# A change to a kernel

A Trainium2 kernel in raw Bass. Each change is traced through the code before it is run; then its result is given, and at the end why.

## The inputs

From the reference program:

~~~python
D_MODEL = 1024
BATCH = 1
SEQ = 512
DEPTH = 2
CHUNK = 64
N_MIXERS = 2
N_LAYERS_A = (DEPTH + 1) // 2
N_LAYERS_B = DEPTH // 2
EPS = 1e-6
DN_HEADS = 8
DN_DK = 128
DN_DV = 128
DN_CONV = 4
DN_QK = DN_HEADS * DN_DK
DN_V = DN_HEADS * DN_DV
DN_CONV_DIM = 2 * DN_QK + DN_V
DN_IN = DN_CONV_DIM + DN_V + 2 * DN_HEADS
SW_HEADS = 16
SW_KV_HEADS = 4
SW_HEAD_DIM = 64
SW_GROUPS = SW_HEADS // SW_KV_HEADS
SW_WINDOW = 128
SW_WINDOW_CHUNKS = SW_WINDOW // CHUNK
SW_IN = (SW_HEADS + 2 * SW_KV_HEADS) * SW_HEAD_DIM
ROPE_THETA = 10000.0
D_FF = 4 * D_MODEL
PLE_DIM = 256
kernel_name = "hybrid_deltanet_swa_sink_encoder"
_drawn_inputs = setup_inputs
def setup_inputs(seed: int = 0) -> dict:
    key = jax.random.key(seed)
    ks = jax.random.split(key, 24)
    f32 = jnp.float32
    nrm = lambda k, shape, scale: jax.random.normal(k, shape, f32) * scale
    return {
        "x": nrm(ks[0], (BATCH, SEQ, D_MODEL), 1.0),
        "p": nrm(ks[1], (DEPTH, BATCH, SEQ, PLE_DIM), 1.0),
        "positions": jax.random.randint(ks[2], (BATCH, 1), 0, 4096, jnp.int32)
                     + jnp.arange(SEQ, dtype=jnp.int32)[None, :],
        "norm_mix": 1.0 + nrm(ks[3], (DEPTH, D_MODEL), 0.02),
        "norm_mlp": 1.0 + nrm(ks[4], (DEPTH, D_MODEL), 0.02),
        "norm_ple": 1.0 + nrm(ks[5], (DEPTH, D_MODEL), 0.02),
        "norm_final": 1.0 + nrm(ks[6], (D_MODEL,), 0.02),
        "dn_w_in": nrm(ks[7], (N_LAYERS_A, D_MODEL, DN_IN), D_MODEL ** -0.5),
        "dn_conv_w": nrm(ks[8], (N_LAYERS_A, DN_CONV, DN_CONV_DIM), DN_CONV ** -0.5),
        "dn_a_log": jnp.log(jax.random.uniform(ks[9], (N_LAYERS_A, DN_HEADS), f32, 1.0, 16.0)),
        "dn_dt_bias": 1.0 + nrm(ks[10], (N_LAYERS_A, DN_HEADS), 0.1),
        "dn_norm_w": 1.0 + nrm(ks[11], (N_LAYERS_A, DN_DV), 0.02),
        "dn_w_out": nrm(ks[12], (N_LAYERS_A, DN_V, D_MODEL), DN_V ** -0.5),
        "sw_w_in": nrm(ks[13], (N_LAYERS_B, D_MODEL, SW_IN), D_MODEL ** -0.5),
        "sw_b_in": nrm(ks[14], (N_LAYERS_B, SW_IN), 0.02),
        "sw_sinks": nrm(ks[15], (N_LAYERS_B, SW_HEADS), 0.5),
        "sw_w_out": nrm(ks[16], (N_LAYERS_B, SW_HEADS * SW_HEAD_DIM, D_MODEL), (SW_HEADS * SW_HEAD_DIM) ** -0.5),
        "sw_b_out": nrm(ks[17], (N_LAYERS_B, D_MODEL), 0.02),
        "mlp_w_up": nrm(ks[18], (DEPTH, D_MODEL, D_FF), D_MODEL ** -0.5),
        "mlp_w_down": nrm(ks[19], (DEPTH, D_FF, D_MODEL), D_FF ** -0.5),
        "ple_w_proj": nrm(ks[20], (DEPTH, PLE_DIM, D_MODEL), PLE_DIM ** -0.5),
        "ple_w_gate": nrm(ks[21], (DEPTH, D_MODEL, D_MODEL), D_MODEL ** -0.5),
    }
def setup_inputs(seed=0):
    import zlib
    import numpy as np
    out = dict(_drawn_inputs(seed))
    spreads = {}
    factors = {'norm_mix': 3.163,
     'norm_mlp': 2.704,
     'norm_ple': 64.0,
     'norm_final': 7.349,
     'dn_dt_bias': 43.844,
     'dn_norm_w': 5.718,
     'sw_b_in': 13.629,
     'sw_sinks': 64.0,
     'sw_b_out': 39.712,
     'dn_a_log': 5.94}
    for name, (base, spread) in spreads.items():
        noise = np.random.default_rng([zlib.crc32(name.encode()), seed]).standard_normal(out[name].shape)
        drawn = base * np.exp(spread * noise) if base else spread * noise
        out[name] = __import__('jax').numpy.asarray(drawn.astype(out[name].dtype))
    for name, factor in factors.items():
        out[name] = (out[name] * factor).astype(out[name].dtype)
    return out
~~~

## The kernel

This version passes the check below. Parts that the changes do not touch are left out, as marked.

~~~python
import math
from contextlib import ExitStack
import numpy as np
import concourse.bass as bass
from concourse import mybir
F32 = mybir.dt.float32
F32R = mybir.dt.float32r
I32 = mybir.dt.int32
ALU = mybir.AluOpType
ACT = mybir.ActivationFunctionType
AX = mybir.AxisListType.X
P = 128
D = 1024
S = 512
KT = D // P
NT = S // P
CH = 64
EPS = 1e-6
HEADS_A = 8
CONV = 4
GATE_COLS = 2 * HEADS_A
EARLY = HEADS_A - 2
# ... lines 23 to 34 left out
def hybrid_trunk(nc, x, p, positions, norm_mix, norm_mlp, norm_ple, norm_final,
# ... lines 36 to 39 left out
    with ctx:
        def sb(name, shape, dt=F32):
            return ctx.enter_context(nc.sbuf_tensor(name, shape, dt))
        def sem(name):
            return ctx.enter_context(nc.semaphore(name))
        hT = sb("hT", [P, KT, S])
        aH, aL = sb("aH", [P, KT, S], F32R), sb("aL", [P, KT, S], F32R)
        bH, bL = sb("bH", [P, KT, S], F32R), sb("bL", [P, KT, S], F32R)
        wRaw = sb("wRaw", [P, 2, PW])
        wH, wL = sb("wH", [P, 2, PW], F32R), sb("wL", [P, 2, PW], F32R)
        psum = ctx.enter_context(nc.psum_tensor("psum", [P, 8, S], F32))
        bank = [psum[:, i, :] for i in range(8)]
        ropeC, ropeS = sb("ropeC", [P, S]), sb("ropeS", [P, S])
        ident = sb("ident", [P, P])
        ones = sb("ones", [P, P])
        rBC = sb("rBC", [P, S])
# ... lines 56 to 58 left out
        sqT = sb("sqT", [P, 2, S])
        sqSum = sb("sqSum", [P, S])
        def rng(i):
            return slice(i * P, (i + 1) * P)
# ... lines 63 to 78 left out
        N_DNOUT = N_DN + 2 * HEADS_A
# ... lines 80 to 98 left out
        def prep_hi(act, n, slot, extra=0):
# ... lines 100 to 104 left out
            last = [nc.scalar.copy(o, r) for o, r in zip(panel_parts(wH, slot, n, True), panel_parts(wRaw, slot, n, False))][-1]
            last.then_inc(panel_hi, 1)
        def prep_lo(dve, n, slot, half=None):
# ... lines 108 to 110 left out
            last = [nc.vector.tensor_tensor(o, r, h_.bitcast(F32), ALU.subtract)
# ... lines 112 to 115 left out
        def product(o, wh, wl, xh, xl, first, last):
            nc.tensor.matmul(o, wh, xh, start=first, stop=False)
# ... lines 118 to 120 left out
        R_BOUT = CONV * 3 * HEADS_A
# ... lines 122 to 128 left out
        def sbd(name, shape, dt=F32):
            return dn_mem.enter_context(nc.sbuf_tensor(name, shape, dt))
        work = sbd("work", [P, 10, S])
        xTok = [work[:, 2 * t:2 * t + 2, :].rearrange("p a b -> p (a b)") for t in range(NT)]
# ... lines 133 to 142 left out
        maskIncl = sbd("maskIncl", [P, P])
        maskLow = sbd("maskLow", [P, P])
        LEVELS = [16, 32, 64]
        maskLev = sbd("maskLev", [P, len(LEVELS), P])
        plusHalf = sbd("plusHalf", [P, NT])
        gw = sbd("gw", [P, KT, GATE_COLS])
        gwH, gwL = sbd("gwH", [P, KT, GATE_COLS], F32R), sbd("gwL", [P, KT, GATE_COLS], F32R)
        convW = colsB[:, 0:CONV * 3 * HEADS_A].rearrange("p (c k) -> p c k", c=CONV)
        aLog = sbd("aLog", [P, HEADS_A])
        dtB = sbd("dtB", [P, HEADS_A])
        rowsA, rowsB = sbd("rowsA", [P, P]), sbd("rowsB", [P, P])
# ... lines 154 to 161 left out
        def consts_sp(sp):
# ... lines 163 to 170 left out
            sp.dma_start(aLog[:], dn_a_log[0:1, :].to_broadcast([P, HEADS_A])).then_inc(const_in, 16)
            sp.dma_start(dtB[:], dn_dt_bias[0:1, :].to_broadcast([P, HEADS_A])).then_inc(const_in, 16)
# ... lines 173 to 183 left out
            sp.dma_start(sinks[:].rearrange("p g j -> p (g j)"), sw_sinks[0:1, :].to_broadcast([P, KVH * GRP])).then_inc(late_in, 16)
            sp.dma_start(vBias[:], sw_b_in[0:1, D + KVH * HD:].to_broadcast([P, KVH * HD])).then_inc(late_in, 16)
        N_CONST = 16 * (7 + 1 + 3)
        N_LATE = 16 * (2 + 2 * GRP + 2 + 2)
        posI = sbd("posI", [P, NT], I32)
        posF = sbd("posF", [P, NT])
        freq = sbd("freq", [P, HALF])
        ang = sbd("ang", [P, 2, NT, HALF])
        turn = sbd("turn", [P, 2, NT, HALF])
        trig = sbd("trig", [P, 2, NT, P])
# ... lines 194 to 198 left out
        def rope_dve(dve):
# ... lines 200 to 204 left out
            for s_ in range(2):
                v.tensor_tensor(ang[:, s_], posF[:].unsqueeze(2).to_broadcast([P, NT, HALF]),
                                freq[:].unsqueeze(1).to_broadcast([P, NT, HALF]), ALU.mult)
# ... lines 208 to 214 left out
            v.tensor_scalar(turn[:], turn[:], big, None, ALU.subtract)
# ... lines 216 to 227 left out
        def rope_act2(act):
            act.wait_ge(trig_done, 1)
            nc.scalar.copy(ropeC[:], bank[6])
            nc.scalar.copy(ropeS[:], bank[7]).then_inc(rope_ok, 1)
        def rope_pe(pe):
            pe.wait_ge(ident_ok, 1)
            pe.wait_ge(trig_ok, 1)
            for s_ in range(2):
                for t in range(NT):
                    last = nc.tensor.transpose(bank[6 + s_][:, rng(t)], trig[:, s_, t, :], ident[:])
# ... lines 238 to 241 left out
        lowBlk = sbd("lowBlk", [P, B16 * (B16 + 1)])
        blk = sbd("blk", [P, 2, B16 * (B16 + 1)])
        terms = sbd("terms", [P, NB * BROW // P])
        half = sbd("half", [P, (B16 // 2) ** 2])
        lowD = nc.dram_tensor("low_blocks", [NB, BROW], F32, kind="Internal")
        invD = nc.dram_tensor("inv_blocks", [2, NB, BROW], F32, kind="Internal")
# ... lines 248 to 255 left out
        def consts_pool(pool):
# ... lines 257 to 261 left out
            g.memset(ident[:], 1.0)
# ... lines 263 to 266 left out
            keep(ident[:], 0, [[-1, P]], 1)
            keep(ident[:], 0, [[1, P]], -1)
# ... lines 269 to 272 left out
            for m in (maskIncl, maskLow, maskLev):
# ... lines 274 to 277 left out
            keep(maskIncl[:], 0, [[1, P]], -1)
            keep(maskLow[:], -1, [[-1, P]], 1)
# ... lines 280 to 293 left out
        ssq = sbd("ssq", [P, NT])
        xScaled = sbd("xScaled", [P, NT, D])
# ... lines 296 to 312 left out
        def first_tr_pe(pe):
            pe.wait_ge(ident_ok, 1)
            for k in range(KT):
# ... lines 316 to 318 left out
                for t in range(NT):
                    if k == 0:
                        pe.wait_ge(x_in[t], 16)
                    last = nc.tensor.transpose(bank[b][:, rng(t)], xTok[t][:, rng(k)], ident[:])
                last.then_inc(x_tr, 1)
            pe.wait_ge(const_in, N_CONST)
            nc.tensor.transpose(bank[4][:, 0:P], rowsA[:], ident[:]).then_inc(cols_done, 1)
            pe.wait_ge(x_scaled, NT - 1)
            pe.wait_ge(x_last, 1)
            for k in range(KT):
# ... lines 329 to 333 left out
                for t in range(NT):
                    last = nc.tensor.transpose(bank[b][:, rng(t)], xScaled[:, t, rng(k)], ident[:])
                last.then_inc(x_tr, 1)
        def first_tr_act(act):
            act.wait_ge(cols_done, 1)
            nc.scalar.copy(colsA[:], bank[4][:, 0:R_NORMW + 1]).then_inc(cols_ok, 1)
# ... lines 340 to 347 left out
        def first_tr_dve(dve):
            dve.wait_ge(cols_ok, 1)
            for k in range(KT):
                dve.wait_ge(x_hi, k + 1)
                nc.vector.scalar_tensor_tensor(out=aL[:, k, :], in0=bank[XB[k % 4]], scalar=gains[:, 0, k:k + 1],
                                               in1=aH[:, k, :].bitcast(F32), op0=ALU.mult, op1=ALU.subtract).then_inc(x_lo, 1)
        G_, B_, NEG_, EG_, ED_, EL_ = range(6)
        gate = sbd("gate", [P, HEADS_A, 6, NT])
        hc = sbd("hc", [P, 2, 6, NT])
        gt = sbd("gt", [P, 8, HEADS_A, NT])
        gw_hi = sem("gw_hi")
        gw_lo = sem("gw_lo")
        gate_raw = sem("gate_raw")
        gate_e = sem("gate_e")
        gate_v = sem("gate_v")
# ... lines 363 to 368 stand in the diff
            act.wait_ge(const_in, N_CONST)
            nc.scalar.copy(gwH[:], gw[:]).then_inc(gw_hi, 1)
        def gates_act2(act):
            act.wait_ge(gateT_done, 1)
            nc.scalar.copy(kHatT[0:GATE_COLS, :], bank[4][0:GATE_COLS, :]).then_inc(gateT_ok, 1)
            prep_hi(act, 1, 1)
            act.wait_ge(cols_done, 2)
            nc.scalar.copy(colsB[:], bank[7][:, 0:R_BK + 2]).then_inc(cols_ok, 1)
            act.drain()
            act.wait_ge(gate_v, 1)
            nc.scalar.activation(gt[:, 1], gt[:, 0], ACT.Abs).then_inc(gate_e, 1)
            nc.scalar.activation(gt[:, 7, :, 0], aLog[:], ACT.Exp)
            act.drain()
            nc.scalar.activation(gt[:, 2], gt[:, 1], ACT.Exp, scale=-1.0)
# ... lines 383 to 390 stand in the diff
            v.tensor_tensor(gwL[:], gw[:], gwH[:].bitcast(F32), ALU.subtract).then_inc(gw_lo, 1)
        def gates_dve2(dve):
            v = nc.vector
            dve.wait_ge(gate_raw, 1)
            dve.wait_ge(const_in, N_CONST)
            v.tensor_tensor(gt[:, 0], logits[:, :, HEADS_A:].rearrange("p t h -> p h t"),
                            dtB[:].unsqueeze(2).to_broadcast([P, HEADS_A, NT]), ALU.add).then_inc(gate_v, 1)
            v.tensor_copy(gt[:, 3], logits[:, :, 0:HEADS_A].rearrange("p t h -> p h t")).then_inc(gate_v, 1)
            dve.wait_ge(gate_e, 2)
# ... lines 400 to 417 left out
            v.scalar_tensor_tensor(out=gate[:, :, G_, :], in0=gt[:, 4], scalar=-1.0,
                                   in1=gt[:, 7, :, 0:1].to_broadcast([P, HEADS_A, NT]), op0=ALU.mult, op1=ALU.mult)
            v.tensor_scalar(gate[:, :, B_, :], gt[:, 3], 1.0, 0.5, ALU.add, ALU.mult)
            dve.drain()
            v.tensor_copy(gt[:, 5], gate[:, :, G_, :]).then_inc(gate_v, 1)
# ... lines 423 to 428 left out
        def gates_pe2(pe):
            pe.wait_ge(rope_ok, 1)
            pe.wait_ge(late_in, N_LATE)
            nc.tensor.transpose(bank[7][:, 0:P], rowsB[:], ident[:]).then_inc(cols_done, 1)
            pe.wait_ge(gateT_ok, 1)
            for t in range(NT):
                last = nc.tensor.transpose(logits[:, t, :], kHatT[0:GATE_COLS, rng(t)], ident[0:GATE_COLS, 0:GATE_COLS])
            last.then_inc(gate_raw, 1)
        def gates_pe3(pe):
# ... lines 438 to 440 left out
            for i, m in enumerate((maskIncl[:], maskLow[:], ones[:])):
                last = nc.tensor.matmul(cums[:, i].rearrange("p h t -> p (h t)"), m, g, start=True, stop=True)
            last.then_inc(gate_cum, 1)
        def t4(buf):
            return buf.rearrange("p (t c) -> p t c", t=NT)
        vF, tanhT = work[:, 2, :], work[:, 3, :]
        qF, kF = [work[:, 0, :], sqT[:, 0, :]], [work[:, 1, :], sqT[:, 1, :]]
        gA, decT, lowT, decC = (t4(work[:, i, :]) for i in range(4, 8))
        attT = [t4(work[:, 8 + i, :]) for i in range(2)]
        sq2 = xScaled[:, 0, :].rearrange("p (a b) -> p a b", a=2)
        inv, decM = t4(xScaled[:, 1, 0:S]), t4(xScaled[:, 1, S:])
        invT, tMask = t4(xScaled[:, 2, 0:S]), t4(xScaled[:, 2, S:])
        solT = [t4(xScaled[:, 3, i * S:(i + 1) * S]) for i in range(2)]
        taps = sbd("taps", [P, CONV, S])
        kDec = [trig[:, i] for i in range(2)]
        vSc = sbd("vSc", [P, 2, NT, P])
        kHatT = sbd("kHatT", [P, S])
        rT, vNew = sbd("rT", [P, P]), sbd("vNew", [P, P])
        state = sbd("state", [P, P])
        oTok = sbd("oTok", [P, NT, P])
        yF = sbd("yF", [P, S])
        oSq = t4(yF[:])
        gNext = sbd("gNext", [P, NT])
        st8 = sbd("st8", [P, 3, NT])
        rq = sbd("rq", [P, 2, NT])
        kc = sbd("kc", [P, 2, NT])
        cK = sbd("cK", [P, 2, NT])
        os4 = sbd("os4", [P, 4, NT])
# ... lines 469 to 472 left out
        tanh_ok = sem("tanh_ok")
        feat_ok = sem("feat_ok")
        nrm = sbd("nrm", [P, 2, NT])
        ss_ok = sem("ss_ok")
        qtr_done = sem("qtr_done")
        g_ok = sem("g_ok")
        gA_ok = sem("gA_ok")
# ... lines 480 to 486 stand in the diff
        kk_done = sem("kk_done")
        kq_done = sem("kq_done")
        att_ok = sem("att_ok")
        ktr_done = sem("ktr_done")
        kd_ok = sem("kd_ok")
        xtr_done = sem("xtr_done")
        xtr_ok = sem("xtr_ok")
# ... lines 494 to 517 left out
        def bc(col):
            return col.unsqueeze(2).to_broadcast([P, NT, P])
        def bm(mask):
            return mask.unsqueeze(1).to_broadcast([P, NT, P])
        def load_dn(sp, h, j):
            for i in range(2):
                dst = wRaw[:, j, i * D:(i + 1) * D].rearrange("p (k n) -> p k n", k=KT)
                sp.dma_start(dst, dn_in_v[:, :, bass.ds(h * P + (2 * j + i) * D, P)]).then_inc(panel_in[j], PANEL_INC // 2)
        def load_panel(sp, h, j):
            sp.wait_ge(panel_lo, 2 * h + j - 1)
            load_dn(sp, h, j)
        def whole(d):
# ... lines 530 to 541 stand in the diff
            sp.wait_ge(blk_out, 32 * a + 32)
            for w, dst in enumerate((inv, invT)):
                sp.dma_start(dst, whole(invD.ap())[:, w]).then_inc(blk_in, 16)
        def dn_sp(sp):
# ... lines 546 to 553 stand in the diff
                load_panel(sp, a + 2, 1)
                load_panel(sp, a + 3, 0)
            blocks_sp(sp, HEADS_A - 3)
            load_panel(sp, HEADS_A - 1, 1)
            dn_out_load(sp, 0)
# ... lines 559 to 565 stand in the diff
            n = N_DNOUT + m
            sp.wait_ge(panel_lo, n - 1)
            dst = wRaw[:, n % 2, 0:EARLY * 256].rearrange("p (k n) -> p k n", k=EARLY)
            v = dn_w_out[0][0:EARLY * P, 256 * m:256 * m + 256].rearrange("(k p) n -> p k n", p=P)
            for q in range(2):
                ks = slice(q * EARLY // 2, (q + 1) * EARLY // 2)
                sp.dma_start(dst[:, ks, :], v[:, ks, :]).then_inc(panel_in[n % 2], PANEL_INC // 2)
        def dn_last_load(sp):
# ... lines 574 to 578 left out
        UNITS = 4 * KT
        OUT_UNITS = KT * EARLY
        BX, BY, BZ = 2, 3, 4
        BW, BS, BO = 5, 6, 7
        def project_pe(pe, h, u0, u1, first=False):
            for u in range(u0, u1):
                b, k = u // KT, u % KT
                if u % (2 * KT) == 0:
                    pe.wait_ge(panel_lo, 2 * h + b // 2 + 1)
                if k == 0 and (b >= 2 or not first):
                    if b == 1:
                        pe.wait_ge(feat_ok, 4 * h - 1)
                    else:
                        pe.wait_ge(taps_ok, 3 * h + (0, 0, 1, 2)[b])
                c = (b % 2) * D + k * P
                last = product(bank[b % 2], wH[:, b // 2, c:c + P], wL[:, b // 2, c:c + P],
                               aH[:, k, :], aL[:, k, :], k == 0, k == KT - 1)
                if k == KT - 1:
                    last.then_inc(tile_done, 1)
        def out_early_pe(pe, u0, u1):
            for u in range(u0, u1):
                m, k = u // EARLY, u % EARLY
                n = N_DNOUT + m // 2
                if k == 0:
                    if m % 2 == 0:
                        pe.wait_ge(panel_lo, n + 1)
                    if m == 0:
                        pe.wait_ge(taps_ok, 3 * HEADS_A)
                    elif m == 1:
                        pe.wait_ge(feat_ok, 4 * HEADS_A - 1)
# ... lines 609 to 619 left out
        def taps_act(act, h, b, first=False):
            act.wait_ge(tile_done, 4 * h + b + 1)
            if b or not first:
                act.wait_ge(feat_ok, 4 * h + b)
            for c in range(CONV):
                last = nc.scalar.activation(taps[:, c, c:S], bank[b % 2][:, 0:S - c], ACT.Copy,
                                            scale=convW[:, CONV - 1 - c, bass.ds(b * HEADS_A + h, 1)])
            last.then_inc(taps_ok, 1)
        def taps_pool(pool, h, b):
            g = nc.gpsimd
            pool.wait_ge(taps_ok, 3 * h + b + 1)
            g.tensor_tensor(taps[:, 0, 1:], taps[:, 0, 1:], taps[:, 1, 1:], ALU.add)
            g.tensor_tensor(taps[:, 2, 3:], taps[:, 2, 3:], taps[:, 3, 3:], ALU.add)
            pool.drain()
            g.tensor_tensor(taps[:, 0, 2:], taps[:, 0, 2:], taps[:, 2, 2:], ALU.add).then_inc(conv_ok, 1)
        def tanh_act(act, h, b):
            act.wait_ge(conv_ok, 3 * h + b + 1)
            if b == 2:
                act.wait_ge(feat_ok, 4 * h + 3)
            nc.scalar.activation(tanhT, taps[:, 0, :], ACT.Tanh, scale=0.5).then_inc(tanh_ok, 1)
# ... lines 640 to 648 left out
        def feat_tr(pe, h, c, s):
            pe.wait_ge(feat_ok, 4 * h + c + 1)
            f, done = ((qF[s], qtr_done), (kF[s], ktr_done))[c]
            per_tile(lambda t: nc.tensor.transpose(bank[(BO, BW)[c]][:, rng(t)], f[:, rng(t)], ident[:])).then_inc(done, 1)
        def squares_act(act, h, c):
            act.wait_ge((qtr_done, ktr_done)[c], h + 1)
            per_tile(lambda t: nc.scalar.activation(sq2[:, c, rng(t)], bank[(BO, BW)[c]][:, rng(t)], ACT.Square,
                                                    accum_out=nrm[:, c, t:t + 1])).then_inc(ss_ok, 1)
        def z_act(act, h):
            act.wait_ge(tile_done, 4 * h + 4)
            act.wait_ge(feat_ok, 4 * h + 2)
            nc.scalar.activation(tanhT, bank[1], ACT.Tanh, scale=0.5).then_inc(tanh_ok, 1)
        def z_dve(dve, h, slot):
# ... lines 662 to 671 stand in the diff
            return last
        VTR = 1
        def dn_step_pe(pe, b, a, p, s, out0=None):
            done = [0 if out0 is None else out0]
            def fill(n):
                if p is not None:
                    n = min(n, UNITS - done[0])
                    project_pe(pe, p, done[0], done[0] + n)
# ... lines 680 to 684 left out
            def walk(n):
# ... lines 686 to 692 left out
                nc.tensor.matmul(bank[BW][:, 0:P], kF[s][:, rng(n)], state[:], start=True, stop=True)
                nc.tensor.matmul(bank[BW][:, P:2 * P], qF[s][:, rng(n)], state[:], start=True, stop=True).then_inc(ws_done, 1)
# ... lines 695 to 705 left out
            def update(n):
                if b is None:
                    return
                pe.wait_ge(vn_ok, 4 * b + n + 1)
                if n == 0:
                    pe.wait_ge(kd_ok, b + 1)
                    pe.wait_ge(att_ok, b + 1)
                else:
                    pe.wait_ge(o_ok, 4 * b + n)
# ... lines 715 to 723 stand in the diff
            def gram_kq():
                per_tile(lambda t: nc.tensor.matmul(bank[BX][:, rng(t)], kF[a_][:, rng(t)], qF[a_][:, rng(t)],
                                                    start=True, stop=True)).then_inc(kq_done, 1)
            def queries_tr():
                if p is None:
                    return
                if b is not None:
# ... lines 731 to 741 left out
            def lower(i):
# ... lines 743 to 746 left out
                per_tile(lambda t: nc.tensor.matmul(bank[BY][:, rng(t)], lowT[:, t, :], inv[:, t, :],
                                                    start=True, stop=True)).then_inc(t_done, 1)
            def corner(i):
# ... lines 750 to 754 left out
                if i < NL - 1:
                    per_tile(lambda t: nc.tensor.matmul(bank[BX][:, rng(t)], invT[:, t, :], tMask[:, t, :],
                                                        start=True, stop=True)).then_inc(p_done, 1)
                else:
                    per_tile(lambda t: nc.tensor.matmul(bank[BX][:, rng(t)], tMask[:, t, :], invT[:, t, :],
                                                        start=True, stop=True)).then_inc(p_done, 1)
            def inv_tr(i):
# ... lines 762 to 764 left out
                per_tile(lambda t: nc.tensor.transpose(bank[BZ][:, rng(t)], inv[:, t, :], ident[:])).then_inc(xtr_done, 1)
            def values_tr():
                pe.wait_ge(feat_ok, 4 * a + 4)
                per_tile(lambda t: nc.tensor.transpose(bank[BZ][:, rng(t)], vF[:, rng(t)], ident[:])).then_inc(vtr_done, 1)
            def out_tr():
# ... lines 770 to 772 left out
                per_tile(lambda t: nc.tensor.transpose(bank[BS][:, rng(t)], oTok[:, t, :], ident[:])).then_inc(otr_done, 1)
            if a is None:
                solve(0)
                fill(1)
                for n in range(NT):
                    if n:
                        walk(n)
                        fill(1)
                        solve(n)
                        fill(1)
                    update(n)
                    fill(1)
# ... lines 785 to 792 stand in the diff
            if b is not None:
                gram_kk()
            update(0)
            fill(2)
            walk(1)
            gram_kq()
            fill(1)
            solve(1)
# ... lines 801 to 832 left out
            fill(UNITS if p is not None else 1)
            return done[0]
        def dn_step_act(act, b, a, p, s, n):
            c_ = nc.scalar
            def q_part(n):
# ... lines 838 to 840 left out
                c_.activation(oTok[:, n, :], bank[BW][:, P:2 * P], ACT.Copy, scale=hc[:, s, EG_, n:n + 1]).then_inc(oq_ok, 1)
            def tail(part):
                if b is None:
                    return
                if part == 0:
                    act.wait_ge(o_ok, 4 * b + 4)
                    c_.activation(oSq, oTok[:], ACT.Square).then_inc(osq_ok, 1)
                else:
                    act.wait_ge(y_ok, b + 1)
                    c_.copy(bH[:, b, :], yF[:]).then_inc(yh_ok, 1)
            def inverse(i):
                act.wait_ge(xtr_done, (NL - 1) * a + i + 1)
                c_.copy(invT, t4(bank[BZ])).then_inc(xtr_ok, 1)
            if a is None:
                for i in range(1, NT):
                    q_part(i)
                prep_hi(act, n, n % 2)
# ... lines 858 to 865 stand in the diff
            tanh_act(act, a, 2)
            if p is not None:
                taps_act(act, p, 0)
            q_part(2)
            if p is not None:
                tanh_act(act, p, 0)
            q_part(3)
            if p is not None:
                taps_act(act, p, 1)
            tail(0)
            prep_hi(act, n + 1, 0)
            if p is not None:
                tanh_act(act, p, 1)
            inverse(0)
            if p is not None:
                taps_act(act, p, 2)
# ... lines 882 to 888 left out
        def dn_step_dve(dve, b, a, p, s, n, reused):
# ... lines 890 to 903 left out
            def advance(n):
                if b is None:
                    return
                if n < NT - 1:
# ... lines 908 to 910 left out
                    else:
                        stt(out=state[:], in0=state[:], scalar=hc[:, s, EL_, n:n + 1], in1=bank[BS][:, 0:P],
# ... lines 913 to 919 left out
            def tail(part):
# ... lines 921 to 930 left out
                elif part == 1:
# ... lines 932 to 935 left out
                    tt(oTok[:], oTok[:], bc(os4[:, 3, :]), ALU.mult).then_inc(on_ok, 1)
# ... lines 937 to 939 left out
                else:
                    dve.wait_ge(yh_ok, b + 1)
                    tt(bL[:, b, :], yF[:], bH[:, b, :].bitcast(F32), ALU.subtract).then_inc(yl_ok, 1)
            def masked(i):
                dve.wait_ge(t_done, NL * a + i + 1)
                tt(tMask, t4(bank[BY]), bm(maskLev[:, i, :]), ALU.mult).then_inc(t_ok, 1)
            def grown(i):
                dve.wait_ge(p_done, NL * a + i + 1)
                src, dst = (inv, inv) if i < NL - 1 else (invT, solT[a_])
                tt(dst, src, t4(bank[BX]), ALU.add).then_inc(x_ok, 1)
# ... lines 950 to 974 left out
            def blocks_inverse(m):
# ... lines 976 to 979 left out
                first, corner, second = corners(xt, m)
                for left, right, out_ in ((low, first, hf), (second.rearrange("p q c i -> p q i c"), hf, corner)):
                    if m == 2:
                        for i in range(m):
                            tt(tm[:, :, :, i], left[:, :, i].unsqueeze(2).to_broadcast([NB, nq, m, m]), right, ALU.mult)
                    else:
                        for q in range(nq):
                            tt(tm[:, q], left[:, q].unsqueeze(1).to_broadcast([NB, m, m, m]),
                               right[:, q].unsqueeze(2).to_broadcast([NB, m, m, m]), ALU.mult)
# ... lines 989 to 994 left out
            v.tensor_copy(hc[:, a_], gate[:, a])
# ... lines 996 to 1003 left out
            tt(kDec[a_], t4(bank[BW]), bc(hc[:, a_, ED_, :]), ALU.mult).then_inc(kd_ok, 1)
            dve.wait_ge(decC_ok, a + 1)
            dve.wait_ge(kk_done, a + 1)
            stt(out=work[:, 6, :], in0=bank[BZ], scalar=-1.0, in1=work[:, 7, :], op0=ALU.mult, op1=ALU.mult).then_inc(low_ok, 1)
# ... lines 1008 to 1013 left out
            if p is not None:
                g_next_dve(dve, p)
# ... lines 1016 to 1031 left out
            tt(attT[a_], t4(bank[BX]), decM, ALU.mult).then_inc(att_ok, 1)
# ... lines 1033 to 1052 left out
            tt(vSc[:, a_], t4(bank[BZ]), bc(kc[:, 1, :]), ALU.mult).then_inc(vs_tok, 1)
# ... lines 1054 to 1065 left out
        def dn_step_pool(pool, b, a, p, s):
            g = nc.gpsimd
            pool.wait_ge(c_ok, a + 1)
            pool.wait_ge(dec_ok, a + 1)
            g.tensor_tensor(decC, decT, bc(cK[:, 1 - s, :]), ALU.mult).then_inc(decC_ok, 1)
            g.tensor_tensor(decM, decT, bm(maskIncl[:]), ALU.mult).then_inc(decM_ok, 1)
            g.tensor_tensor(kc[:, 1, :], st8[:, 2, :], plusHalf[:], ALU.pow).then_inc(vs_ok, 1)
            g.tensor_tensor(rq[:, 1 - s, :], st8[:, 0, :], minusHalf[:, 0:NT], ALU.pow)
            if p is not None:
                taps_pool(pool, p, 0)
                gA_pool(pool, p)
                taps_pool(pool, p, 1)
            if b is not None:
                os_pool(pool, b)
            if p is not None:
                taps_pool(pool, p, 2)
        def os_pool(pool, b):
            pool.wait_ge(os_ok, b + 1)
            nc.gpsimd.tensor_tensor(os4[:, 2, :], os4[:, 0, :], minusHalf[:, 0:NT], ALU.pow).then_inc(or_ok, 1)
        PAIRS = (HEADS_A - 2) // 2
        def dn_pe(pe):
            project_pe(pe, 0, 0, 4, first=True)
# ... lines 1088 to 1094 stand in the diff
            feat_tr(pe, 0, 1, 0)
            dn_step_pe(pe, None, 0, 1, 1)
            with pe.Fori(0, PAIRS) as i:
                dn_step_pe(pe, 2 * i, 2 * i + 1, 2 * i + 2, 0)
                dn_step_pe(pe, 2 * i + 1, 2 * i + 2, 2 * i + 3, 1)
# ... lines 1100 to 1108 stand in the diff
                squares_act(act, 0, c)
            prep_hi(act, 2, 0)
            dn_step_act(act, None, 0, 1, 1, 3)
            with act.Fori(0, PAIRS) as i:
                dn_step_act(act, 2 * i, 2 * i + 1, 2 * i + 2, 0, 4 * i + 5)
                dn_step_act(act, 2 * i + 1, 2 * i + 2, 2 * i + 3, 1, 4 * i + 7)
            dn_step_act(act, HEADS_A - 2, HEADS_A - 1, None, 0, N_DNOUT + 1)
            dn_step_act(act, HEADS_A - 1, None, None, 1, N_DNOUT + 4)
        def dn_dve(dve):
            for b in range(2):
                silu_dve(dve, 0, b, 0, False)
            dve.wait_ge(gate_e, 3)
            nc.vector.tensor_scalar(gate[:, :, NEG_, :], gate[:, :, EG_, :], -1.0, None, ALU.mult)
            prep_lo(dve, 2, 0)
            dve.drain()
            dn_step_dve(dve, None, 0, 1, 1, 3, False)
            with dve.Fori(0, PAIRS) as i:
                dn_step_dve(dve, 2 * i, 2 * i + 1, 2 * i + 2, 0, 4 * i + 5, True)
                dn_step_dve(dve, 2 * i + 1, 2 * i + 2, 2 * i + 3, 1, 4 * i + 7, True)
            dn_step_dve(dve, HEADS_A - 2, HEADS_A - 1, None, 0, N_DNOUT + 1, True)
            dn_step_dve(dve, HEADS_A - 1, None, None, 1, N_DNOUT + 4, True)
        def dn_pool(pool):
            taps_pool(pool, 0, 0)
            gA_pool(pool, 0)
            taps_pool(pool, 0, 1)
            taps_pool(pool, 0, 2)
            dn_step_pool(pool, None, 0, 1, 1)
            with pool.Fori(0, PAIRS) as i:
                dn_step_pool(pool, 2 * i, 2 * i + 1, 2 * i + 2, 0)
                dn_step_pool(pool, 2 * i + 1, 2 * i + 2, 2 * i + 3, 1)
            dn_step_pool(pool, HEADS_A - 2, HEADS_A - 1, None, 0)
            os_pool(pool, HEADS_A - 1)
        dn_mem.close()
        acc = sb("acc", [P, KT, S])
        pleT = sb("pleT", [P, KT, S])
        mlp_mem = ExitStack()
# ... lines 1145 to 1148 left out
        pH, pL = sbm("pH", [P, 2, S], F32R), sbm("pL", [P, 2, S], F32R)
        hid = sbm("hid", [P, 2, S])
        hid2 = sbm("hid2", [P, 2, S])
        rSq = sbm("rSq", [P, S])
        diag = sbm("diag", [P, NT, P])
        gA2, gB2 = sbm("gA2", [P, 2, S]), sbm("gB2", [P, 2, S])
# ... lines 1155 to 1188 left out
        def next_dve(dve, u, m):
# ... lines 1190 to 1192 left out
            nc.vector.scalar_tensor_tensor(out=NEXT[u][1][:, m, :], in0=hT[:, m, :], scalar=gains[:, u + 1, m:m + 1],
                                           in1=NEXT[u][0][:, m, :].bitcast(F32), op0=ALU.mult, op1=ALU.subtract).then_inc(next_lo, 1)
# ... lines 1195 to 1206 left out
        def norm_pe_sum(pe, u):
            pe.wait_ge(sq_used, 8 * u + 8)
            for t in range(NT):
                last = nc.tensor.matmul(bank[7][:, t:t + 1], sqSum[:, rng(t)], ones[:, 0:1], start=True, stop=True)
            last.then_inc(n_sum, 1)
        def norm_dve(dve, u):
# ... lines 1213 to 1221 left out
            nc.vector.tensor_tensor(diag[:], ident[:].unsqueeze(1).to_broadcast([P, NT, P]),
                                    rCol.unsqueeze(2).to_broadcast([P, NT, P]), ALU.mult).then_inc(n_diag, 1)
# ... lines 1224 to 1226 left out
        def norm_act(act, u):
            act.wait_ge(n_bc, u + 1)
            nc.scalar.copy(rBC[:], bank[7]).then_inc(n_ok, 1)
# ... lines 1230 to 1296 left out
        def up_pe(pe, i, g, n0, u, X, Y, first):
            def part(m, ks):
                s = (n0 + m // 2) % 2
                for k in ks:
                    if m == 0 and first:
# ... lines 1302 to 1305 left out
            if first:
# ... lines 1307 to 1311 left out
            for m in range(2 if first else 0, KT):
# ... lines 1313 to 1347 left out
        def up_dve(dve, i, g, n0, Y, extra):
            for m in range(KT):
# ... lines 1350 to 1355 left out
                nc.vector.tensor_tensor(Y[1][:, m, :], hid2[:, m % 2, :], Y[0][:, m, :].bitcast(F32), ALU.subtract).then_inc(hid_lo, 1)
# ... lines 1357 to 1413 left out
        def mlp_sp(sp, i, n0):
            up, down = mlp_w_up[i], mlp_w_down[i]
            with sp.Fori(0, GROUPS) as g:
                for j in range(4):
                    n = n0 + 8 * g + j
                    sp.wait_ge(panel_lo, n - 1)
                    v = up[:, bass.ds(g * D + 256 * j, 256)].rearrange("(k p) n -> p k n", p=P)
# ... lines 1421 to 1423 left out
                for j in range(4):
                    n = n0 + 8 * g + 4 + j
                    sp.wait_ge(panel_lo, n - 1)
                    for q in range(2):
                        v = down[bass.ds(g * D + q * S, S), 256 * j:256 * j + 256].rearrange("(k p) n -> p k n", p=P)
# ... lines 1429 to 1432 left out
        def ple_in_pe(pe, i):
            pe.wait_ge(p_in, 16 * (i + 1))
            for c in range(2):
                for t in range(NT):
                    last = nc.tensor.transpose(bank[2 + c][:, rng(t)], pTok[:, t, rng(c)], ident[:])
                last.then_inc(ptr_done, 1)
        def ple_in_act(act, i):
            for c in range(2):
                act.wait_ge(ptr_done, 2 * i + c + 1)
                nc.scalar.copy(pH[:, c, :], bank[2 + c]).then_inc(p_hi, 1)
        def ple_in_dve(dve, i):
            for c in range(2):
                dve.wait_ge(p_hi, 2 * i + c + 1)
                nc.vector.tensor_tensor(pL[:, c, :], bank[2 + c], pH[:, c, :].bitcast(F32), ALU.subtract).then_inc(p_lo, 1)
# ... lines 1447 to 1471 left out
        def ple_act(act, i, n0, u):
            for m in range(KT):
# ... lines 1474 to 1476 left out
                nc.scalar.copy(pleT[:, m, :], bank[m % 4]).then_inc(ple_ok, 1)
# ... lines 1478 to 1518 left out
        def stack_parts(a):
            rows = [a[:, 2 * i:2 * i + 2, :].rearrange("p a b -> p (a b)") for i in range(4)]
            return [[rows[0][:, f * S:(f + 1) * S] for f in range(2)], rows[1:3], [rows[3], qkLast[:]]]
        qkLast = sb("qkLast", [P, 2 * S])
# ... lines 1523 to 1529 left out
        qS = sb("qS", [P, 2, 2, S // CH, 2, CH])
        kS = sb("kS", [P, 2 * S + 2 * P])
# ... lines 1532 to 1569 left out
        def stack(queue, w, f):
            queue.wait_ge(qk_r, 4 * w + f + 1)
            for g in range(KVH):
# ... lines 1573 to 1576 left out
                else:
                    dst = kS[r:r + HALF, (g % 2) * S:(g % 2 + 1) * S]
# ... lines 1579 to 1593 left out
        def att_pe(pe, u, X):
# ... lines 1595 to 1622 left out
            for t in range(NT):
                for k in range(KT):
                    w = [w_[:, n % 2, k * 256:(k + 1) * 256] for w_ in (wH, wL)]
                    o = bank[2 + t // 2][:, (t % 2) * 256:(t % 2) * 256 + 256]
                    nc.tensor.matmul(o, X[0][:, k, rng(t)], w[0], start=(k == 0), stop=False)
                    nc.tensor.matmul(o, X[1][:, k, rng(t)], w[0], start=False, stop=False)
                    last = nc.tensor.matmul(o, X[0][:, k, rng(t)], w[1], start=False, stop=(k == KT - 1))
                if t % 2:
                    last.then_inc(tile_done, 1)
            def scores(i, heads=range(2)):
# ... lines 1633 to 1636 left out
                for c in range(2):
                    apart = S // 2 if c else S // 2 - CH
                    nk = 2 if c or t else 1
                    for jp in heads:
                        o = bank[i % 4][:, (2 * c + jp) * P:(2 * c + jp) * P + nk * CH].rearrange("p (a k) -> p a k", a=nk)
                        q = qS[rows, jp, g % 2, 2 * t + c].rearrange("p r c -> p (r c)")
                        k = kS[rows, (g % 2) * S + t * CH:(g % 2) * S + t * CH + 2 * apart].rearrange("p (a k) -> p a k", a=2)[:, 0:nk, 0:CH]
# ... lines 1644 to 1673 left out
            for i in range(ATB):
# ... lines 1675 to 1682 left out
                for e in range(GRP):
                    nk = P if t or e >= 2 else CH
                    last = nc.tensor.transpose(bank[4 + i % 2][0:nk, rng(e)], probs[i % 2][:, e, 0:nk], ident[:])
# ... lines 1686 to 1689 left out
        def att_act(act, u, O):
# ... lines 1691 to 1699 left out
            def exps(i):
# ... lines 1701 to 1704 left out
                for e in range(GRP):
                    nk = P if t or e >= 2 else CH
                    last = a_.activation(probs[i % 2][:, e, 0:nk], bank[i % 4][:, e * P:e * P + nk], ACT.Exp, bias=mx[:, 3, e:e + 1],
                                         scale=SCALE, accum_out=mx[:, 4, e:e + 1])
                last.then_inc(sc_read, 1)
                a_.activation(mx[:, 5, :], mx[:, 2, :], ACT.Exp).then_inc(ex_ok, 1)
            def keep(i):
                act.wait_ge(ptr2_done, i + 1)
                if i < KVH:
                    a_.copy(probsT[i % 2][0:CH, 0:2 * P], bank[4 + i % 2][0:CH, 0:2 * P])
                    a_.copy(probsT[i % 2][:, 2 * P:], bank[4 + i % 2][:, 2 * P:]).then_inc(pt_ok[0], 1)
                else:
                    a_.copy(probsT[i % 2], bank[4 + i % 2]).then_inc(pt_ok[0], 1)
            def out_hi(i):
                t, g = i // KVH, i % KVH
                if g % 2:
                    act.wait_ge(pv_done, i + 1)
                    a = g // 2
                    a_.copy(O[0][:, GRP * a:GRP * a + GRP, rng(t)].rearrange("p j (c q) -> p j c q", c=2),
                            bank[6 + i // 2 % 2].rearrange("p (c j q) -> p j c q", c=2, j=GRP)).then_inc(o_hi, 1)
            def out_panel_hi(q):
                c = slice(q * S, (q + 1) * S)
# ... lines 1727 to 1729 left out
                a_.copy(wH[:, N_SWOUT % 2, c], wRaw[:, N_SWOUT % 2, c]).then_inc(sw_hi if q < KVH - 1 else panel_hi, 1)
# ... lines 1731 to 1742 left out
        def att_dve(dve, u, O):
# ... lines 1744 to 1750 left out
            for j in range(GRP + 1):
# ... lines 1752 to 1765 left out
                tt(placed(qkRot, j, 0), by_chunk(rot[0], j), by_chunk(rot[1], j), ALU.subtract).then_inc(qk_r, 1)
# ... lines 1767 to 1775 left out
            def maxima(i):
# ... lines 1777 to 1787 left out
                tt(mx[:, 2, :], sinks2[:, g].rearrange("p c b -> p (c b)"), mx[:, 1, :], ALU.subtract)
                v.tensor_scalar(mx[:, 3, :], mx[:, 1, :], -1.0, None, ALU.mult).then_inc(mx_ok, 1)
            def out_lo(i):
                t, g = i // KVH, i % KVH
                if g % 2:
                    a = g // 2
                    dve.wait_ge(o_hi, i // 2 + 1)
                    hi, lo = (o[:, GRP * a:GRP * a + GRP, rng(t)].rearrange("p j (c q) -> p j c q", c=2) for o in O)
                    tt(lo, bank[6 + i // 2 % 2].rearrange("p (c j q) -> p j c q", c=2, j=GRP), hi.bitcast(F32), ALU.subtract).then_inc(o_lo, 1)
            def out_panel_lo(q):
                c = slice(q * S, (q + 1) * S)
# ... lines 1799 to 1802 left out
                last = tt(wL[:, N_SWOUT % 2, c], wRaw[:, N_SWOUT % 2, c], wH[:, N_SWOUT % 2, c].bitcast(F32), ALU.subtract)
# ... lines 1804 to 1807 left out
            for i in range(ATB):
# ... lines 1809 to 1814 left out
                if i < KVH:
                    tt(probs[i % 2][:, 0:2, 0:CH], probs[i % 2][:, 0:2, 0:CH], mx[:, 1, 0:2].unsqueeze(2).to_broadcast([P, 2, CH]), ALU.mult)
                    tt(probs[i % 2][:, 2:4], probs[i % 2][:, 2:4], mx[:, 1, 2:4].unsqueeze(2).to_broadcast([P, 2, P]), ALU.mult).then_inc(pr_ok, 1)
                else:
                    tt(probs[i % 2], probs[i % 2], mx[:, 1, :].unsqueeze(2).to_broadcast([P, GRP, P]), ALU.mult).then_inc(pr_ok, 1)
# ... lines 1820 to 1843 left out
        def final_pe(pe):
            def part(src, i):
                for t in range(NT):
                    last = nc.tensor.matmul(bank[7][:, 3 * t + i:3 * t + i + 1], src[:, rng(t)], ones[:, 0:1], start=True, stop=True)
                return last
            def turn_back(i):
# ... lines 1850 to 1852 left out
                for k in range(4):
                    last = nc.tensor.transpose(bank[i % 6][:, rng(k)], acc[:, 4 * hf + k, rng(t)], ident[:])
# ... lines 1855 to 1873 left out
        def final_sp(sp):
            for i in range(2 * NT):
                t, hf = i // 2, i % 2
                sp.wait_ge(fout_ok[hf], t + 1)
                sp.dma_start(out_v[t * P:(t + 1) * P, hf * S:(hf + 1) * S], pleT[:, i, :]).then_inc(out_done, 16)
# ... lines 1879 to 1924 left out
        @block.vector
        def _(dve):
            rope_dve(dve)
            raw_dve(dve, 0, 2)
            first_norm_dve(dve)
            raw_dve(dve, 2, KT)
            gates_dve(dve)
            first_tr_dve(dve)
            prep_lo(dve, 0, 0)
            prep_lo(dve, 1, 1)
            gates_dve2(dve)
            g_next_dve(dve, 0)
            dn_dve(dve)
            dn_last_dve(dve)
            mlp_dve(dve, 0, N_MLP0, 1, X_A, X_B)
            ple_dve(dve, 0, N_PLE0, 2)
            att_dve(dve, 3, X_A)
            out_dve(dve, N_SWOUT, 3, colsB[:, R_BOUT:R_BOUT + KT])
            mlp_dve(dve, 1, N_MLP1, 4, X_B, X_A)
            ple_dve(dve, 1, N_PLE1, 5)
            norm_dve(dve, 5)
            final_dve(dve)
        @block.tensor
# ... lines 1948 to 1963 left out
def kernel(**inputs):
# ... lines 1965 to 1970 left out
    for name in _INS:
        a = _np.ascontiguousarray(inputs[name])
        arrays[f"in_{name}"] = a
        args.append(nc.dram_tensor(f"in_{name}", a.shape, _mybir.dt.from_np(a.dtype), kind="ExternalInput").ap())
    args.append(nc.dram_tensor("out_0", (1, S, D), F32, kind="ExternalOutput").ap())
# ... lines 1976 to 1978 left out
~~~

## The check

Each version is built for the chip and then run in the instruction-level simulator with its race detector on. The run must end, and the outputs must be finite and agree with the reference within bounds. A version can fail by a data race, a semaphore race, a deadlock, NaN or inf, wrong values, a read of memory that it has not written, or a refusal by the build. The simulator fills memory that was never written with NaN and refuses most reads of bytes that still belong to an earlier tile.

## Change 1, to the kernel above

~~~diff
--- before.py
+++ after.py
@@ -363,6 +363,14 @@
         gate_cum = sem("gate_cum")
         gateT_done = sem("gateT_done")
         gateT_ok = sem("gateT_ok")
+        gcum_ok = sem("gcum_ok")
+        gcumT_done = sem("gcumT_done")
+        grow_ok = sem("grow_ok")
+        grow_out = sem("grow_out")
+        g_in = sem("g_in")
+        gCum = sbd("gCum", [P, HEADS_A * NT])
+        gRows = sbd("gRows", [HEADS_A * NT, P])
+        growD = nc.dram_tensor("decay_rows", [HEADS_A, S], F32, kind="Internal")
         logits = bank[6][:, 0:NT * GATE_COLS].rearrange("p (t c) -> p t c", t=NT)
         cums = bank[5][:, 0:3 * HEADS_A * NT].rearrange("p (q h t) -> p q h t", q=3, h=HEADS_A)
         def gates_act(act):
@@ -383,8 +391,15 @@
             act.wait_ge(gate_v, 2)
             nc.scalar.activation(gt[:, 3], gt[:, 3], ACT.Tanh, scale=0.5).then_inc(gate_e, 1)
         def gates_act3(act):
+            nc.scalar.activation(gate[:, :, EG_:EL_ + 1, :].rearrange("p h q t -> p q h t"), cums, ACT.Exp).then_inc(gate_e, 1)
+        def cums_act(act):
             act.wait_ge(gate_cum, 1)
-            nc.scalar.activation(gate[:, :, EG_:EL_ + 1, :].rearrange("p h q t -> p q h t"), cums, ACT.Exp).then_inc(gate_e, 1)
+            nc.scalar.copy(gCum[:].rearrange("p (h t) -> p h t", h=HEADS_A), cums[:, 0]).then_inc(gcum_ok, 1)
+            act.wait_ge(gcumT_done, 1)
+            nc.scalar.copy(gRows[:], bank[4][0:HEADS_A * NT, 0:P]).then_inc(grow_ok, 1)
+        def cums_pe(pe):
+            pe.wait_ge(gcum_ok, 1)
+            nc.tensor.transpose(bank[4][0:HEADS_A * NT, 0:P], gCum[:], ident[:]).then_inc(gcumT_done, 1)
         def gates_dve(dve):
             v = nc.vector
             dve.wait_ge(gw_hi, 1)
@@ -480,7 +495,6 @@
         st_ok = sem("st_ok")
         c_ok = sem("c_ok")
         vs_ok = sem("vs_ok")
-        dec_done = sem("dec_done")
         dec_ok = sem("dec_ok")
         decC_ok = sem("decC_ok")
         decM_ok = sem("decM_ok")
@@ -530,12 +544,17 @@
             return d.rearrange("w (t b) r -> w t (b r)", t=NT)[:, :, 0:P * P].rearrange("w t (p c) -> p w t c", c=P)
         def diagonal(d):
             return d[:, :, 0:B16 * P].rearrange("w b (r c) -> b w r c", c=P)[:, :, :, 0:B16]
-        def blocks_sp(sp, a):
+        def load_decay(sp, h):
+            sp.dma_start(work[:, 4, :], growD.ap()[bass.ds(h, 1), :].to_broadcast([P, S])).then_inc(g_in, 16)
+        def blocks_sp(sp, a, more=True):
             lo = lowD.ap().unsqueeze(0)
             sp.wait_ge(low_ok, a + 1)
             sp.dma_start(whole(lo)[:, 0], lowT).then_inc(low_out, 16)
             sp.wait_ge(low_out, 16 * a + 16)
             sp.dma_start(lowBlk[0:NB, 0:B16 * B16].rearrange("b (r c) -> b r c", c=B16), diagonal(lo)[:, 0]).then_inc(low_in, 16)
+            if more:
+                sp.wait_ge(dec_ok, a + 1)
+                load_decay(sp, a + 1)
             sp.wait_ge(blk_ok, a + 1)
             for w in range(2):
                 sp.dma_start(diagonal(invD.ap())[:, w], blk[0:NB, w, 0:B16 * B16].rearrange("b (r c) -> b r c", c=B16)).then_inc(blk_out, 16)
@@ -546,8 +565,13 @@
             sp.wait_ge(blank_ok, 1)
             for w in range(2):
                 sp.dma_start(invD.ap()[w].rearrange("b r -> (b r)").rearrange("(p c) -> p c", p=P), terms[:]).then_inc(blank_out, 16)
-            for n in range(2, 5):
+            for n in range(2, 4):
                 load_panel(sp, n // 2, n % 2)
+            sp.wait_ge(grow_ok, 1)
+            sp.dma_start(growD.ap().rearrange("h (t p) -> (h t) p", p=P), gRows[:]).then_inc(grow_out, 16)
+            sp.wait_ge(grow_out, 16)
+            load_decay(sp, 0)
+            load_panel(sp, 2, 0)
             sp.wait_ge(blank_out, 32)
             with sp.Fori(0, HEADS_A - 3) as a:
                 blocks_sp(sp, a)
@@ -559,7 +583,7 @@
             blocks_sp(sp, HEADS_A - 2)
             dn_out_load(sp, 1)
             dn_out_load(sp, 2)
-            blocks_sp(sp, HEADS_A - 1)
+            blocks_sp(sp, HEADS_A - 1, False)
             dn_out_load(sp, 3)
             dn_last_load(sp)
         def dn_out_load(sp, m):
@@ -662,10 +686,12 @@
             dve.wait_ge(tanh_ok, 4 * h + 3)
             nc.vector.scalar_tensor_tensor(out=zF[slot], in0=tanhT, scalar=1.0, in1=bank[1], op0=ALU.add, op1=ALU.mult).then_inc(feat_ok, 1)
         def g_next_dve(dve, h):
-            nc.vector.tensor_copy(gNext[:], gate[:, h, G_, :]).then_inc(g_ok, 1)
+            nc.vector.tensor_copy(gNext[:], gCum[:].rearrange("p (h t) -> p h t", h=HEADS_A)[:, h, :]).then_inc(g_ok, 1)
         def gA_pool(pool, h):
+            pool.wait_ge(g_in, 16 * h + 16)
             pool.wait_ge(g_ok, h + 1)
-            nc.gpsimd.tensor_tensor(gA, bm(maskLow[:]), bc(gNext[:]), ALU.mult).then_inc(gA_ok, 1)
+            per_tile(lambda t: nc.gpsimd.tensor_scalar(gA[:, t, :], gA[:, t, :], gNext[:, t:t + 1], 0.0,
+                                                       ALU.subtract, ALU.min)).then_inc(gA_ok, 1)
         def per_tile(fn):
             for t in range(NT):
                 last = fn(t)
@@ -715,9 +741,6 @@
                 if n < NT - 1:
                     nc.tensor.matmul(bank[BS][:, 0:P], kDec[s][:, n, :], vNew[:], start=True, stop=True).then_inc(su_done, 1)
                 nc.tensor.matmul(bank[BO][:, P:2 * P], attT[s][:, n, :], vNew[:], start=True, stop=True).then_inc(av_done, 1)
-            def decay():
-                pe.wait_ge(gA_ok, a + 1)
-                per_tile(lambda t: nc.tensor.matmul(bank[BY][:, rng(t)], gA[:, t, :], maskIncl[:], start=True, stop=True)).then_inc(dec_done, 1)
             def gram_kk():
                 per_tile(lambda t: nc.tensor.matmul(bank[BZ][:, rng(t)], kF[a_][:, rng(t)], kF[a_][:, rng(t)],
                                                     start=True, stop=True)).then_inc(kk_done, 1)
@@ -785,8 +808,8 @@
                 fill(OUT_UNITS)
                 out_tr()
                 return
-            decay()
             if b is None:
+                pe.wait_ge(grow_ok, 1)
                 gram_kk()
             pe.wait_ge(ss_ok, 2 * a + 2)
             solve(0)
@@ -858,8 +881,8 @@
                 tail(0)
                 tail(1)
                 return
-            act.wait_ge(dec_done, a + 1)
-            c_.activation(decT, t4(bank[BY]), ACT.Exp).then_inc(dec_ok, 1)
+            act.wait_ge(gA_ok, a + 1)
+            c_.activation(decT, gA, ACT.Exp).then_inc(dec_ok, 1)
             z_act(act, a)
             prep_hi(act, n, 1)
             q_part(1)
@@ -1088,7 +1111,9 @@
             gates_pe2(pe)
             project_pe(pe, 0, 4, 24, first=True)
             gates_pe3(pe)
-            project_pe(pe, 0, 24, UNITS, first=True)
+            project_pe(pe, 0, 24, 28, first=True)
+            cums_pe(pe)
+            project_pe(pe, 0, 28, UNITS, first=True)
             pe.wait_ge(cols_ok, 1)
             feat_tr(pe, 0, 0, 0)
             pe.wait_ge(gate_e, 3)
@@ -1100,9 +1125,11 @@
             done = dn_step_pe(pe, HEADS_A - 2, HEADS_A - 1, None, 0, 0)
             dn_step_pe(pe, HEADS_A - 1, None, None, 1, done)
         def dn_act(act):
-            for b in range(2):
-                taps_act(act, 0, b, first=True)
-                tanh_act(act, 0, b)
+            taps_act(act, 0, 0, first=True)
+            tanh_act(act, 0, 0)
+            taps_act(act, 0, 1, first=True)
+            cums_act(act)
+            tanh_act(act, 0, 1)
             gates_act3(act)
             taps_act(act, 0, 2)
             for c in range(2):
~~~

### Trace

1. The hunks, in order.
- 363: adds five semaphores, SBUF `gCum` [128, 32] and `gRows` [32, 128], DRAM `decay_rows` [8, 512].
- 383: moves the `gate_cum` wait out of `gates_act3` into a new `cums_act`; adds `cums_pe` (bank 4).
- 480: drops `dec_done`.
- 530: adds `load_decay` (DRAM to `work[:, 4, :]`, `g_in`); `blocks_sp` gains a load of head a+1.
- 546 and 559: store `gRows` and load head 0 before panel 4; the last `blocks_sp` has `more=False`.
- 662: `g_next_dve` copies from `gCum`; `gA_pool` subtracts and clamps in place.
- 715 and 785: remove `decay()` from PE; the first step waits on `grow_ok`.
- 858: ACT exponentiates `gA` instead of bank 3.
- 1088 and 1100: place `cums_pe` after unit 28 and `cums_act` after `taps_act(0, 1)`.

2. Is the mathematics the same? The old product was `gA.T @ maskIncl` with `gA[k, m] = [k > m] g[k]`, which gives the sum of g over m < k <= n, and 0 for n <= m. The new form takes cum[n] on the row, subtracts cum[m] per partition and takes the minimum with 0. `G_` is built with scalar -1.0 from what the printed lines suggest is a nonnegative pair, so cum decreases; n < m then gives a value of at least 0, clamped to 0. The diagonal subtracts a number from its transposed copy and gives 0. Large gates leave far-off-diagonal entries hugely negative, whose exp is 0. The forms agree.

3. Are layout and shapes consistent? `cums` is viewed as `p q h t`; `cums[:, 0]` is [128, 8, 4] and goes to `gCum` in h, t order. The transpose gives [32, 128] in `bank[4][0:32, 0:P]`. `growD` viewed as `(h t) p` is [32, 128]. A head's row is 512 values in t, p order, which is what `t4(work[:, 4, :])` reads. The shapes close.

4. Does `load_decay` overwrite `gA` while it is read? For a = 0 the load of head 1 waits `dec_ok` 1, which ACT raises after reading `gA` for head 0. ACT itself waited `gA_ok` 1, so Pool is done too. In the middle, a = 3 loads head 4 after `dec_ok` 4. Last, a = 6 loads head 7, and a = 7 loads none. Loads total 1 + 7 = 8, `g_in` ends at 128, and head 7 waits 16*7+16 = 128. Only one such load is ever in flight, because `dec_ok` needs `gA_ok`, which needs the previous `g_in`; so the count is not mixed, the condition the Trainium skill's DMA page sets for sharing a semaphore.

5. Does `work[:, 4]` still hold `xTok[2]` at the first load? That load follows `grow_ok`, which follows `gcumT_done`, a PE transpose issued after `first_tr_pe`. The PSUM page states that matmuls finish in program order, so the PE reads are over. Other readers of `xTok` lie partly in left-out lines, but the gates were computed from their results.

6. Can the new SP wait hang? Panels 2 and 3 wait `panel_lo` 1 and 2, met by `prep_lo(dve, 0, 0)` and `prep_lo(dve, 1, 1)`. `grow_ok` needs PE at unit 28. Unit 24 is b = 3, k = 0 and waits `taps_ok` 2, which ACT raises in `taps_act(0, 1)` just before `cums_act`. Panel 4 comes after and waits `panel_lo` 3 from `prep_lo(dve, 2, 0)`, whose panel was already loaded. No cycle is found.

7. Does bank 4 collide? `cums_pe` writes it, ACT reads it after `gcumT_done`, and the first `gram_kk` waits `grow_ok`. Bank 5 is read by ACT after `gate_cum`. PE reaches bank 5 again in `feat_tr(0, 1 or 0)` under existing waits such as `gate_e` 3, which follows `gates_act3`. Closed. The Pool operands are all in SBUF, with a [P, 1] scalar, so GpSimd's PSUM ban is respected.

8. Who writes `gCum` before its first read? Its only writer is ACT: `nc.scalar.copy(gCum[:]..., cums[:, 0]).then_inc(gcum_ok, 1)`. Its readers are PE, which waits `gcum_ok`, and DVE in `g_next_dve`. That function holds no wait. For `gate` none was needed in the old form, since DVE had written `gate[:, :, G_, :]` itself in `gates_dve2`, with `dve.drain()` after it. The only printed wait on `gcum_ok` is PE's.

9. Where does the first call stand? In the vector block: `gates_dve2(dve)`, then `g_next_dve(dve, 0)`, then `dn_dve(dve)`. No hunk touches that block. Left-out lines 423 to 428 are older lines and cannot name the new semaphore. Could an older wait there cover the write indirectly? On ACT, `cums_act` stands after `taps_act(act, 0, 1, first=True)`. With b = 1 that call does `act.wait_ge(feat_ok, 1)`. `feat_ok` 1 is the first silu feature, made by `silu_dve(dve, 0, 0, 0, False)` inside `dn_dve`, whose body is left out; `feat_tr` waiting `4 * h + c + 1` fixes its count at 1. On DVE that stands after `g_next_dve(dve, 0)`. So ACT cannot have written `gCum` when DVE copies it.

10. Is it then a race, or certain? DVE reads, then completes silu, then raises `feat_ok`; ACT waits for it and later writes. The read is ordered before the write, on every schedule. `gCum` is a fresh tensor with no other writer, so the copy of head 0 into `gNext` takes bytes that nothing has written, NaN in the simulator. If the run went on, `gA_pool(pool, 0)` would subtract `gNext`, and the decay for head 0 would be wrong.

11. Later calls, for heads 1 to 7, come in `dn_step_dve` after data that depends on ACT's later work, so `gCum` is written by then. Only the first call is at fault.

12. Weighing: layout, DMA reuse, banks and waits hold. The certain fault is the DVE copy for head 0, made before `cums_act` can run, so the earliest failure expected is a read of never-written `gCum`; NaN downstream is its consequence and the nearest alternative label. A race report is less likely because the order is fixed.

Verdict before the run: it reads memory that it has not written, or goes out of bounds (chance of passing: 4 in 100).

### Result

The version read memory that it had not written, or went out of bounds.

~~~text
RuntimeError: Attempt to read data for sbuf tensor gCum (id: 54) accessed memory that's uninitialized
~~~

## Trying a fix

Steps 8 to 10 found this fault. The tensor `gCum` that the message names is read by `g_next_dve(dve, 0)` before `cums_act` can write it. A repair must wait for `gcum_ok` between the two first silu calls: `silu_dve(dve, 0, 1, 0, False)` needs Pool to pass `gA_pool`.

~~~diff
--- before.py
+++ after.py
@@ -1145,4 +1145,7 @@
             for b in range(2):
                 silu_dve(dve, 0, b, 0, False)
+                if b == 0:
+                    dve.wait_ge(gcum_ok, 1)
+                    g_next_dve(dve, 0)
             dve.wait_ge(gate_e, 3)
             nc.vector.tensor_scalar(gate[:, :, NEG_, :], gate[:, :, EG_, :], -1.0, None, ALU.mult)
@@ -1961,5 +1964,4 @@
             prep_lo(dve, 1, 1)
             gates_dve2(dve)
-            g_next_dve(dve, 0)
             dn_dve(dve)
             dn_last_dve(dve)
~~~

The first silu lets ACT pass `taps_act(act, 0, 1, first=True)` and write `gCum`; DVE then copies it and raises `g_ok`. Pool passes `gA_pool(pool, 0)` and reaches `taps_pool(pool, 0, 1)`, which the second silu likely needs, so no cycle is seen. Counts of `g_ok` and `gcum_ok` stay as they were. The remaining risk is a race that the first fault hid, perhaps from the removed `decay()` waits, on bank 3 or `work[:, 4, :]`; passing is likelier. Chance of passing: 78 in 100.

The patched version passed the check.

The run confirms that the moved copy, its wait and the existing Pool order work together in the simulator; the patched version was not run on a chip. The patch cures the fault and keeps the whole change, but DVE's second silu now stands behind `gcum_ok`. That this silu needs Pool past `gA_pool`, which the cause states flatly, rests partly on the left-out body of `silu_dve`. The move and the wait were not tested apart. That a repair must wait between the two silu calls holds only while the other queues keep their order: with `gA_pool(pool, 0)` placed after `taps_pool(pool, 0, 1)`, the printed lines would let DVE wait for `gcum_ok` after the second silu.

## Why change 1 failed

The deciding rule comes from the code: a cross-engine read needs waits that order it after the write, directly or through other engines, as the Trainium skill's architecture page says of independent engines. The old source was safe because DVE itself wrote `gate[:, :, G_, :]` in `gates_dve2`, with `dve.drain()` after it. A chip would be harmed: `gNext` would take stale SBUF bytes and head 0's decay would be wrong (not run).

The trace in hindsight. Two details of the trace are wrong: in step 1, `cums_pe` stands after units 0 to 27 and so before unit 28; in step 7, only `feat_tr(pe, 0, 1, 0)` writes bank 5, while `feat_tr(pe, 0, 0, 0)` writes bank 7. Steps 8 and 9 decided the verdict, and both hold. The recounts agree: seven `load_decay` calls from `blocks_sp` plus one make 8, so `g_in` ends at 128, and unit 24 waits `taps_ok` 2. Step 9 rested partly on the left-out body of `silu_dve`, and step 5 on left-out readers of `xTok`. The refusal agrees with step 10's order; that it holds on every schedule comes from the waits. The run of the patched version showed no second fault, and it supports the layout, bank and hang checks, with the per-tile `gA_pool` and the Pool order unchanged, in the simulator only.

To carry over. When a helper's source moves to a buffer written by another engine, check that waits, direct or through other engines, order its earliest call after the new producer's write, and trace whether that producer itself waits on something that the reading engine issues after the call; if so, adding a wait in place would hang, and the order must change, by moving the call, the producer or what the producer waits for.
